# A change to a kernel

A Trainium2 kernel in Tile for eight cores. Each change is traced through the code before it is run; then its result is given, and at the end why.

## The inputs

From the reference program:

~~~python
D_MODEL = 1024
BATCH = 1
SEQ = 1024
DEPTH = 1
GMLP_WIDTH = D_MODEL
GMLP_GROUPS = 8
GMLP_GROUP_DIM = GMLP_WIDTH // GMLP_GROUPS
GMLP_CHUNK = 128
HGRN_HEADS = 8
HGRN_DK = 128
HGRN_DV = D_MODEL // HGRN_HEADS
HGRN_KEY_WIDTH = HGRN_HEADS * HGRN_DK
HGRN_VAL_WIDTH = HGRN_HEADS * HGRN_DV
HGRN_CHUNK = 64
HGRN_SCALE = HGRN_DK ** -0.5
N_BRANCHES = 2
D_FF = -(-(8 * D_MODEL) // (3 * 256)) * 256
IN_SIZES = (GMLP_WIDTH, GMLP_WIDTH, HGRN_KEY_WIDTH, HGRN_KEY_WIDTH,
            HGRN_VAL_WIDTH, HGRN_VAL_WIDTH, D_MODEL, D_MODEL)
IN_WIDTH = sum(IN_SIZES)
NORM_EPS = 1e-6
kernel_name = "gmlp_hgrn2_gated_hybrid_block"
_drawn_inputs = setup_float32
def setup_float32(seed: int = 0) -> dict:
    key = jax.random.key(0)
    ks = jax.random.split(key, 16)
    f32 = jnp.float32
    def normal(k, shape, scale):
        return jax.random.normal(k, shape, f32) * scale
    return {
        "x": normal(ks[0], (BATCH, SEQ, D_MODEL), 1.0),
        "norm_mix_g": 1.0 + normal(ks[1], (DEPTH, D_MODEL), 0.05),
        "w_in": normal(ks[2], (DEPTH, D_MODEL, IN_WIDTH), D_MODEL ** -0.5),
        "gmlp_ln_g": 1.0 + normal(ks[3], (DEPTH, GMLP_WIDTH), 0.05),
        "gmlp_ln_b": normal(ks[4], (DEPTH, GMLP_WIDTH), 0.02),
        "gmlp_w_s": normal(ks[5], (DEPTH, GMLP_GROUPS, GMLP_CHUNK, GMLP_CHUNK), GMLP_CHUNK ** -0.5),
        "gmlp_b_s": 1.0 + normal(ks[6], (DEPTH, GMLP_GROUPS, GMLP_CHUNK), 0.1),
        "hgrn_lb_table": normal(ks[7], (DEPTH + 1, HGRN_KEY_WIDTH), 0.5),
        "hgrn_norm_g": 1.0 + normal(ks[8], (DEPTH, HGRN_DV * HGRN_HEADS), 0.05),
        "w_branch_a": normal(ks[9], (DEPTH, GMLP_WIDTH, D_MODEL), GMLP_WIDTH ** -0.5),
        "w_branch_b": normal(ks[10], (DEPTH, HGRN_VAL_WIDTH, D_MODEL), HGRN_VAL_WIDTH ** -0.5),
        "w_out": normal(ks[11], (DEPTH, D_MODEL, D_MODEL), D_MODEL ** -0.5),
        "norm_ffn_g": 1.0 + normal(ks[12], (DEPTH, D_MODEL), 0.05),
        "w_gate_up": normal(ks[13], (DEPTH, D_MODEL, 2 * D_FF), D_MODEL ** -0.5),
        "w_down": normal(ks[14], (DEPTH, D_FF, D_MODEL), D_FF ** -0.5),
        "norm_final_g": 1.0 + normal(ks[15], (D_MODEL,), 0.05),
    }
def setup_float32(seed=0):
    import zlib
    import numpy as np
    out = dict(_drawn_inputs(seed))
    spreads = {}
    factors = {'gmlp_ln_g': 4.974,
     'gmlp_ln_b': 24.535,
     'hgrn_norm_g': 3.755,
     'gmlp_b_s': 2.959,
     'norm_ffn_g': 2.784}
    for name, (base, spread) in spreads.items():
        noise = np.random.default_rng([zlib.crc32(name.encode()), seed]).standard_normal(out[name].shape)
        drawn = base * np.exp(spread * noise) if base else spread * noise
        out[name] = __import__('jax').numpy.asarray(drawn.astype(out[name].dtype))
    for name, factor in factors.items():
        out[name] = (out[name] * factor).astype(out[name].dtype)
    return out
def setup_inputs():
    return {k: jnp.asarray(v).astype(jnp.bfloat16) for k, v in setup_float32(0).items()}
~~~

## The kernel

This version passes the check below.

~~~python
import math
import concourse.bass as bass
import concourse.tile as tile
from concourse import mybir
from concourse.kernels.custom_comms.operand import get_peer_info
from concourse.libnrt import PhysicalAddress, logical_to_physical_core_id
F32 = mybir.dt.float32
BF16 = mybir.dt.bfloat16
ACTF = mybir.ActivationFunctionType
ALU = mybir.AluOpType
ALL = ("core_a", "core_b", "hbm")
EPS = 1e-6
S, D, P = 1024, 1024, 128
NT = S // P
KO = D // P
DFF = 2816
NB = 11
OWN_FIRST = 3
def rank_pa(arm, r):
    base = arm.logical - arm.logical % 8
    return PhysicalAddress.from_phys(logical_to_physical_core_id(base + r, arm.node_id_4), node_id=arm.node_id_4)
def input_shard_spec():
    return {
        "gmlp_ln_g": (None, ALL),
        "gmlp_ln_b": (None, ALL),
        "gmlp_w_s": (None, ALL, None, None),
        "gmlp_b_s": (None, ALL, None),
        "hgrn_lb_table": (None, ALL),
        "hgrn_norm_g": (None, ALL),
        "w_down": (None, "hbm", None),
    }
def kernel(tc, ins, outs):
    nc = tc.nc
    out = outs[0]
    x = ins["x"][0]
    w_in = ins["w_in"][0].rearrange("(ko p) (j h c) -> p ko j h c", p=P, j=8, h=8)
    wa_d = ins["w_branch_a"][0].rearrange("(ko p) n -> p ko n", p=P)
    wb_d = ins["w_branch_b"][0].rearrange("(ko p) n -> p ko n", p=P)
    wo_d = ins["w_out"][0].rearrange("(ko p) n -> p ko n", p=P)
    gu_d = ins["w_gate_up"][0].rearrange("(ko p) (t m n) -> p ko t m n", p=P, t=2, m=2)
    dn_d = ins["w_down"][0].rearrange("(j p) n -> p j n", p=P)
    pid = nc.sync.partition_id()
    par = pid & 1
    def after(inst, on):
        tc.add_manual_dep(inst.ins, on.ins.name,
                          mybir.DependencyInfo(mybir.DependencyClass.Sync, mybir.DependencyReason.DATA),
                          reason="keep the DMA queues short around exchanges")
    from contextlib import ExitStack
    with ExitStack() as es:
        cst = es.enter_context(tc.sbuf_pool(name="cst", bufs=1))
        wts = es.enter_context(tc.sbuf_pool(name="wts", bufs=1))
        big = es.enter_context(tc.sbuf_pool(name="big", bufs=1))
        pmm = es.enter_context(tc.psum_pool(name="pmm", bufs=1))
        def mm_ps(shape=(P, 512), dt=F32, name="mm"):
            return pmm.tile(list(shape), dt, name=name, tag="mm", bufs=4)
        def tp_ps(shape=(P, 1024), dt=BF16, name="tp"):
            return pmm.tile(list(shape), dt, name=name, tag="tp", bufs=2)
        def sm_ps(shape=(P, 512), dt=F32, name="sm"):
            return pmm.tile(list(shape), dt, name=name, tag="sm", bufs=2)
        def q8(shape, name):
            return big.tile(list(shape), BF16, name=name, tag="q8", bufs=6)
        st_mine = cst.tile([P, NT, 2], F32, name="st_mine")
        st_all = cst.tile([P, 8, NT, 2], F32, name="st_all")
        gt_mine = cst.tile([P, 8, 256], BF16, name="gt_mine")
        gt_all = cst.tile([P, 8, 256], BF16, name="gt_all")
        aT_mine = cst.tile([P, 8, P], BF16, name="aT_mine")
        aT_all = cst.tile([P, 8, P], BF16, name="aT_all")
        oT_mine = cst.tile([P, 8, P], BF16, name="oT_mine")
        oT_all = cst.tile([P, 8, P], BF16, name="oT_all")
        es1 = ExitStack()
        s1 = es1.enter_context(tc.sbuf_pool(name="s1", bufs=1))
        cc = es1.enter_context(
            tc.collective(
                replica_groups=[list(range(8))],
                shared_outs=[st_all[:], gt_all[:], aT_all[:], oT_all[:]],
                sems=4,
            )
        )
        s_st, s_gt, s_a, s_o = cc.sems
        x_d = x.rearrange("(i p) d -> i p d", p=P)
        xq = [q8((P, 4, D), f"xq{h}") for h in range(2)]
        wq = [q8((P, KO, 4, P), f"wq{h}") for h in range(2)]
        xT = [q8((P, KO, 512), f"xT{h}") for h in range(2)]
        xts = [xq[i // 4][:, i % 4, :] for i in range(NT)]
        PARTS = [3, 2, 0, 5, 1, 4, 6, 7]
        def wslot(slot):
            return wq[slot // 4][:, :, slot % 4, :]
        def load_x(i):
            return nc.sync.dma_start(out=xts[i], in_=x_d[i])
        def load_w(slot):
            return nc.sync.dma_start(
                out=wslot(slot),
                in_=w_in[:, :, PARTS[slot], bass.ds(pid, 1), :].rearrange("p ko o c -> p ko (o c)"),
            )
        vec = cst.tile([32, P], BF16, name="vec")
        nc.vector.memset(vec[:], 0.0)
        warm = cst.tile([P, 512], BF16, name="warm")
        nc.vector.memset(warm[:], 0.0)
        nc.scalar.dma_start(out=vec[0:8, :], in_=ins["norm_mix_g"].rearrange("o (k c) -> (o k) c", c=P))
        nc.scalar.dma_start(out=vec[8:16, :], in_=ins["norm_ffn_g"].rearrange("o (k c) -> (o k) c", c=P))
        nc.scalar.dma_start(out=vec[16:17, :], in_=ins["gmlp_ln_g"][:, :])
        nc.scalar.dma_start(out=vec[17:18, :], in_=ins["hgrn_norm_g"][:, :])
        nc.scalar.dma_start(out=vec[18:20, :], in_=ins["hgrn_lb_table"][:, :])
        for i in range(0, 4):
            load_x(i)
        load_w(0)
        load_w(1)
        for i in range(4, 8):
            load_x(i)
        load_w(4)
        load_w(5)
        bsr = cst.tile([1, P], BF16, name="bsr")
        nc.sync.dma_start(out=bsr[:], in_=ins["gmlp_b_s"][0])
        wsr = cst.tile([P, P], BF16, name="wsr")
        nc.sync.dma_start(out=wsr[:], in_=ins["gmlp_w_s"][0, 0])
        lnb = cst.tile([P, P], BF16, name="lnb")
        nc.sync.dma_start(out=lnb[:], in_=ins["gmlp_ln_b"][0:1, :].to_broadcast([P, P]))
        loads = [load_w(2), load_w(3), load_w(6), load_w(7)]
        def load(out, in_, depth=3):
            d = nc.sync.dma_start(out=out, in_=in_)
            after(d, loads[-depth])
            loads.append(d)
            return d
        wa, wb, wo = [wts.tile([P, KO, D], BF16, name=nm) for nm in ("wa", "wb", "wo")]
        for t, src in ((wa, wa_d), (wb, wb_d), (wo, wo_d)):
            for h in range(4):
                load(t[:, h * 2 : h * 2 + 2, :], src[:, h * 2 : h * 2 + 2, :])
        xown = cst.tile([P, D], BF16, name="xown")
        load(xown[:], x.rearrange("(i p) d -> p i d", p=P)[:, bass.ds(pid, 1), :].rearrange("p o d -> p (o d)"))
        fing = cst.tile([P, D], BF16, name="fing")
        load(fing[:], ins["norm_final_g"].rearrange("(o d) -> o d", o=1).to_broadcast([P, D]))
        ident = cst.tile([P, P], BF16, name="ident")
        nc.gpsimd.memset(ident[:], 0.0)
        nc.gpsimd.affine_select(out=ident[:], in_=ident[:], pattern=[[-1, P]], compare_op=ALU.not_equal,
                                fill=1.0, base=0, channel_multiplier=1)
        wps_ = sm_ps()
        for _ in range(9):
            nc.tensor.matmul(wps_[:], lhsT=warm[:, 0:P], rhs=warm[:], start=True, stop=True)
        dum = cst.tile([P, 1], F32, name="dum")
        nc.scalar.activation(dum[:], warm[:, 0:1], ACTF.Gelu_apprx_tanh)
        mhalf = cst.tile([P, NT], F32, name="mhalf")
        nc.gpsimd.memset(mhalf[:], -0.5)
        def rsqrt(out_t, ms):
            n = out_t.shape[1]
            nc.gpsimd.tensor_scalar(out=out_t[:], in0=ms[:], scalar1=EPS, scalar2=None, op0=ALU.add)
            nc.gpsimd.tensor_tensor(out=out_t[:], in0=out_t[:], in1=mhalf[:, 0:n], op=ALU.pow)
        def norm_x(i, evac):
            sq = s1.tile([P, D], BF16, name="sq", tag="xs", bufs=3)
            ss = s1.tile([P, 1], F32, name="ss", bufs=3)
            nc.scalar.activation(sq[:], xts[i], ACTF.Square, scale=1.0 / 32.0, accum_out=ss[:])
            r = s1.tile([P, 1], F32, name="r", bufs=3)
            rsqrt(r, ss)
            xs = s1.tile([P, D], BF16, name="xs", tag="xs", bufs=3)
            nc.vector.tensor_scalar(out=xs[:], in0=xts[i], scalar1=r[:], scalar2=None, op0=ALU.mult)
            tp = tp_ps((P, KO, P))
            for k in range(KO):
                nc.tensor.transpose(tp[:, k, :], xs[:, k * P : (k + 1) * P], ident[:])
            dst = xT[i // 4][:, :, (i % 4) * P : (i % 4 + 1) * P]
            if evac == "v":
                nc.vector.tensor_copy(out=dst, in_=tp[:])
            else:
                nc.scalar.copy(out=dst, in_=tp[:])
        norm_x(0, "v")
        vps = sm_ps((P, 32), BF16)
        nc.tensor.transpose(vps[:], vec[:], ident[0:32, 0:32])
        vt = cst.tile([P, 32], F32, name="vt")
        nc.vector.tensor_copy(out=vt[:], in_=vps[:])
        g_mix, g_ffn = vt[:, 0:8], vt[:, 8:16]
        ln_g = vt[:, 16:17]
        def fold(slot, eng=None):
            w = wslot(slot)
            (eng or nc.gpsimd).tensor_tensor(out=w, in0=w, in1=g_mix.unsqueeze(2).to_broadcast([P, KO, P]), op=ALU.mult)
        norm_x(1, "a")
        norm_x(2, "v")
        fold(0)
        norm_x(3, "v")
        fold(1)
        hg05 = cst.tile([P, 1], F32, name="hg05")
        nc.vector.tensor_scalar(out=hg05[:], in0=vt[:, 17:18], scalar1=0.5, scalar2=None, op0=ALU.mult)
        dl = cst.tile([P, 1], F32, name="dl")
        nc.vector.tensor_sub(out=dl[:], in0=vt[:, 18:19], in1=vt[:, 19:20])
        thl = cst.tile([P, 1], F32, name="thl")
        nc.scalar.activation(thl[:], dl[:], ACTF.Tanh, scale=0.5)
        lb = cst.tile([P, 1], F32, name="lb")
        nc.vector.tensor_scalar(out=lb[:], in0=thl[:], scalar1=0.5, scalar2=0.5, op0=ALU.mult, op1=ALU.add)
        c1 = cst.tile([P, 1], F32, name="c1")
        nc.vector.tensor_scalar(out=c1[:], in0=lb[:], scalar1=-0.5, scalar2=0.5, op0=ALU.mult, op1=ALU.add)
        c0 = cst.tile([P, 1], F32, name="c0")
        nc.vector.tensor_add(out=c0[:], in0=lb[:], in1=c1[:])
        nc1 = cst.tile([P, 1], F32, name="nc1")
        nc.vector.tensor_scalar(out=nc1[:], in0=c1[:], scalar1=-1.0, scalar2=None, op0=ALU.mult)
        epst = cst.tile([P, 1], F32, name="epst")
        nc.vector.memset(epst[:], EPS)
        lnsc = cst.tile([P, 1], F32, name="lnsc")
        nc.vector.memset(lnsc[:], -0.5 * math.log(128.0))
        th = s1.tile([P, S], F32, name="th")
        qs = s1.tile([P, S], F32, name="qs")
        uT = s1.tile([P, S], BF16, name="uT")
        gs = s1.tile([P, S], BF16, name="gs")
        vg = s1.tile([P, NT, P], BF16, name="vg")
        iv = s1.tile([P, NT, P], BF16, name="iv")
        bst = s1.tile([P, NT, 6], F32, name="bst")
        def projT(slot, h):
            ps = mm_ps()
            for k in range(KO):
                nc.tensor.matmul(ps[:], lhsT=wslot(slot)[:, k, :], rhs=xT[h][:, k, :],
                                 start=(k == 0), stop=(k == KO - 1))
            return ps
        def f_half(h):
            ps = projT(0, h)
            nc.scalar.activation(th[:, h * 512 : h * 512 + 512], ps[:], ACTF.Tanh, scale=0.5)
        def q_half(h):
            ps = projT(1, h)
            nc.vector.tensor_copy(out=qs[:, h * 512 : h * 512 + 512], in_=ps[:])
        def u_half(h):
            ps = projT(2, h)
            nc.scalar.activation(uT[:, h * 512 : h * 512 + 512], ps[:], ACTF.Gelu_apprx_tanh)
        def g_half(h):
            ps = projT(3, h)
            thg = s1.tile([P, 512], F32, name="thg")
            nc.scalar.activation(thg[:], ps[:], ACTF.Tanh, scale=0.5)
            nc.vector.scalar_tensor_tensor(out=gs[:, h * 512 : h * 512 + 512], in0=thg[:], scalar=1.0, in1=ps[:],
                                           op0=ALU.add, op1=ALU.mult)
        def rows(c2, s0):
            ps = mm_ps((P, 2, 256))
            for e in range(2):
                c = 2 * c2 + e
                for k in range(KO):
                    nc.tensor.matmul(ps[:, e, :], lhsT=xT[c // 4][:, k, (c % 4) * P : (c % 4 + 1) * P],
                                     rhs=wq[1][:, k, s0 : s0 + 2, :],
                                     start=(k == 0), stop=(k == KO - 1))
            return ps
        def vi_evac(c2, ps):
            nc.scalar.activation(vg[:, 2 * c2 : 2 * c2 + 2, :], ps[:, :, 0:128], ACTF.Gelu_apprx_tanh)
            for e in range(2):
                c = 2 * c2 + e
                nc.vector.bn_stats(out=bst[:, c, :], in_=vg[:, c, :])
                nc.vector.bn_aggr(out=st_mine[:, c, :], in_=bst[:, c, :])
        def iv_evac(c2, ps):
            nc.vector.tensor_copy(out=iv[:, 2 * c2 : 2 * c2 + 2, :], in_=ps[:, :, 128:256])
        f_half(0)
        norm_x(4, "v")
        norm_x(5, "a")
        q_half(0)
        fold(4)
        fold(5)
        norm_x(6, "v")
        norm_x(7, "v")
        vi0 = rows(0, 0)
        iv_evac(0, vi0)
        vi_evac(0, vi0)
        f_half(1)
        q_half(1)
        fold(2)
        fold(3)
        vis = [vi0] + [rows(c2, 0) for c2 in range(1, 4)]
        rst = cst.tile([P, 8, 64], F32, name="rst")
        nc.gpsimd.memset(rst[:], 1.0)
        nc.gpsimd.memset(rst[:, :, 0:1], 0.0)
        ones = cst.tile([P, P], BF16, name="ones")
        nc.gpsimd.memset(ones[:], 1.0)
        A = s1.tile([P, 16, 64], F32, name="A")
        Dm = s1.tile([P, 16, 64], F32, name="Dm")
        qin = s1.tile([P, S], BF16, name="qin")
        kin = s1.tile([P, S], BF16, name="kin")
        kT = s1.tile([P, NT, P], BF16, name="kT")
        lfs, kks = [], []
        for h in range(2):
            lf = s1.tile([P, 512], F32, name="lf", bufs=2)
            nc.scalar.activation(lf[:], th[:, h * 512 : h * 512 + 512], ACTF.Ln, scale=c1[:], bias=c0[:])
            lfs.append(lf)
        for h in range(2):
            sl = slice(h * 512, (h + 1) * 512)
            c8 = slice(h * 8, h * 8 + 8)
            nc.vector.tensor_tensor_scan(out=A[:, c8, :].rearrange("p a b -> p (a b)"),
                                         data0=rst[:].rearrange("p a b -> p (a b)"),
                                         data1=lfs[h][:], initial=0.0, op0=ALU.mult, op1=ALU.add)
            nc.vector.tensor_tensor(out=Dm[:, c8, :], in0=A[:, c8, :],
                                    in1=A[:, c8, 31:32].to_broadcast([P, 8, 64]), op=ALU.subtract)
            kk = s1.tile([P, 512], F32, name="kk", bufs=2)
            nc.vector.tensor_scalar(out=kk[:], in0=th[:, sl], scalar1=nc1[:], scalar2=c1[:],
                                    op0=ALU.mult, op1=ALU.add)
            dmf = Dm[:, c8, :].rearrange("p a b -> p (a b)")
            E2 = s1.tile([P, 512], F32, name="E2")
            nc.scalar.activation(E2[:], dmf, ACTF.Exp, scale=-1.0)
            E1 = s1.tile([P, 512], F32, name="E1")
            nc.scalar.activation(E1[:], dmf, ACTF.Exp, bias=lnsc[:])
            nc.vector.tensor_tensor(out=kin[:, sl], in0=kk[:], in1=E2[:], op=ALU.mult)
            nc.vector.tensor_tensor(out=qin[:, sl], in0=qs[:, sl], in1=E1[:], op=ALU.mult)
        gexp = cst.tile([P, 16], F32, name="gexp")
        nc.vector.tensor_copy(out=gexp[:], in_=Dm[:, :, 63])
        nc.vector.tensor_add(out=gexp[:, 0:15], in0=gexp[:, 0:15], in1=A[:, 1:16, 31])
        gl = cst.tile([P, 16], F32, name="gl")
        nc.scalar.activation(gl[:], gexp[:], ACTF.Exp)
        for c2 in range(1, 4):
            iv_evac(c2, vis[c2])
            vi_evac(c2, vis[c2])
        inc = cc.remote_dma_broadcast_einops(
            st_all[:].rearrange("p r c s -> p r (c s)"), st_mine[:].rearrange("p c s -> p (c s)"),
            remote_sem=s_st, repeat="R p c -> S p R c")
        cc.wait_inc(s_st, inc, acquire=[st_all[:]])
        wps = tp_ps((P, P))
        nc.tensor.transpose(wps[:], wsr[:], ident[:])
        wsT0 = cst.tile([P, P], BF16, name="wsT0")
        nc.scalar.copy(out=wsT0[:], in_=wps[:])
        wsT = cst.tile([P, P], BF16, name="wsT")
        nc.gpsimd.affine_select(out=wsT[:], in_=wsT0[:], pattern=[[1, P]], compare_op=ALU.is_ge,
                                fill=0.0, base=0, channel_multiplier=-1)
        msk_f = cst.tile([P, P], F32, name="msk_f")
        nc.gpsimd.memset(msk_f[:], 1.0)
        nc.gpsimd.affine_select(out=msk_f[:], in_=msk_f[:], pattern=[[1, P]], compare_op=ALU.is_ge,
                                fill=0.0, base=0, channel_multiplier=-1)
        nc.gpsimd.memset(msk_f[0:64, 64:128], 0.0)
        msk = cst.tile([P, 4, P], mybir.dt.uint8, name="msk")
        for i in range(4):
            nc.gpsimd.tensor_copy(out=msk[:, i, :], in_=msk_f[:])
        scT = [cst.tile([P, 4, P], BF16, name=f"scT{h}") for h in range(2)]
        nc.gpsimd.memset(scT[0][:], 0.0)
        nc.gpsimd.memset(scT[1][:], 0.0)
        fold(6)
        fold(7)
        for h in range(2):
            tp = tp_ps((P, 4, P))
            for c in range(4):
                t0 = (h * 4 + c) * P
                nc.tensor.transpose(tp[:, c, :], kin[:, t0 : t0 + P], ident[:])
            nc.scalar.copy(out=kT[:, h * 4 : h * 4 + 4, :], in_=tp[:])
        Us = [None] * 16
        state = [None]
        def p_mm(g):
            pp = [sm_ps((P, 4, P)) for _ in range(2)]
            for c in range(8 * g, min(8 * g + 8, 15)):
                b, r0 = c // 2, (c % 2) * 64
                nc.tensor.matmul(pp[c % 2][:, b % 4, :], lhsT=kT[r0 : r0 + 64, b, :], rhs=iv[r0 : r0 + 64, b, :],
                                 start=True, stop=True)
            return pp
        def chain(g, pp):
            for c in range(8 * g, min(8 * g + 8, 15)):
                pc = pp[c % 2][:, (c // 2) % 4, :]
                Vn = s1.tile([P, P], F32, name="V", bufs=4)
                if state[0] is None:
                    nc.vector.tensor_copy(out=Vn[:], in_=pc)
                else:
                    nc.vector.scalar_tensor_tensor(out=Vn[:], in0=state[0][:], scalar=gl[:, c - 1 : c],
                                                   in1=pc, op0=ALU.mult, op1=ALU.add)
                state[0] = Vn
                U = s1.tile([P, P], BF16, name="U", bufs=15)
                if c % 2 == 0:
                    nc.scalar.activation(U[:], Vn[:], ACTF.Copy, scale=gl[:, c : c + 1])
                else:
                    nc.gpsimd.tensor_scalar(out=U[:], in0=Vn[:], scalar1=gl[:, c : c + 1], scalar2=None, op0=ALU.mult)
                Us[c + 1] = U
        def scores(h):
            sc = mm_ps((P, 4, P))
            for c in range(4):
                t0 = (h * 4 + c) * P
                nc.tensor.matmul(sc[:, c, :], lhsT=kin[:, t0 : t0 + P], rhs=qin[:, t0 : t0 + P],
                                 start=True, stop=True)
            nc.vector.copy_predicated(out=scT[h][:], mask=msk[:], data=sc[:])
        def o_mm(h):
            ops = mm_ps((P, 4, P))
            for c in range(4):
                b = h * 4 + c
                nc.tensor.matmul(ops[:, c, :], lhsT=iv[:, b, :], rhs=scT[h][:, c, :], start=True, stop=False)
                for e in range(2):
                    ch = 2 * b + e
                    if ch == 0:
                        continue
                    nc.tensor.matmul(ops[:, c, e * 64 : e * 64 + 64], lhsT=Us[ch][:],
                                     rhs=qin[:, ch * 64 : ch * 64 + 64], start=False, stop=(e == 1))
            o2 = s1.tile([P, 512], BF16, name="o2", bufs=2)
            nc.scalar.activation(o2[:], ops[:].rearrange("p a b -> p (a b)"), ACTF.Square)
            return ops, o2
        p0 = p_mm(0)
        u_half(0)
        chain(0, p0)
        scores(0)
        u_half(1)
        p1 = p_mm(1)
        chain(1, p1)
        g_half(0)
        scores(1)
        o0 = o_mm(0)
        cps = tp_ps((P, P), F32)
        nc.tensor.matmul(cps[:], lhsT=lnb[:], rhs=wsT[:], start=True, stop=False)
        nc.tensor.matmul(cps[:], lhsT=ones[0:1, :], rhs=bsr[:], start=False, stop=True)
        Cc = cst.tile([P, 1, P], F32, name="Cc")
        nc.scalar.copy(out=Cc[:, 0, :], in_=cps[:])
        m2 = s1.tile([P, 8, NT], F32, name="m2")
        nc.gpsimd.tensor_tensor(out=m2[:], in0=st_all[:, :, :, 0], in1=st_all[:, :, :, 0], op=ALU.mult)
        nc.gpsimd.tensor_tensor(out=m2[:], in0=m2[:], in1=st_all[:, :, :, 1], op=ALU.add)
        mu = s1.tile([P, NT], F32, name="mu")
        nc.vector.reduce_sum(out=mu[:], in_=st_all[:, :, :, 0].rearrange("p r c -> p c r"), axis=mybir.AxisListType.X)
        ex = s1.tile([P, NT], F32, name="ex")
        nc.vector.reduce_sum(out=ex[:], in_=m2[:].rearrange("p r c -> p c r"), axis=mybir.AxisListType.X)
        nc.vector.tensor_scalar(out=mu[:], in0=mu[:], scalar1=0.125, scalar2=None, op0=ALU.mult)
        mm_ = s1.tile([P, NT], F32, name="mm_")
        nc.vector.tensor_mul(out=mm_[:], in0=mu[:], in1=mu[:])
        var = s1.tile([P, NT], F32, name="var")
        nc.vector.scalar_tensor_tensor(out=var[:], in0=ex[:], scalar=0.125, in1=mm_[:], op0=ALU.mult, op1=ALU.subtract)
        nc.vector.tensor_scalar(out=var[:], in0=var[:], scalar1=0.0, scalar2=None, op0=ALU.max)
        rv = s1.tile([P, NT], F32, name="rv")
        rsqrt(rv, var)
        g_half(1)
        o1 = o_mm(1)
        for h in range(2):
            sl = slice(h * 512, (h + 1) * 512)
            mx = mm_ps((P, 4, P))
            for c in range(4):
                b = h * 4 + c
                vl = s1.tile([P, P], BF16, name="vl", bufs=4)
                nc.vector.tensor_scalar(out=vl[:], in0=vg[:, b, :], scalar1=mu[:, b : b + 1], scalar2=rv[:, b : b + 1],
                                        op0=ALU.subtract, op1=ALU.mult)
                nc.tensor.matmul(mx[:, c, :], lhsT=vl[:], rhs=wsT[:], start=True, stop=True)
            t1 = s1.tile([P, 4, P], F32, name="t1", tag="kk", bufs=2)
            nc.vector.scalar_tensor_tensor(out=t1[:], in0=mx[:], scalar=ln_g, in1=Cc[:].to_broadcast([P, 4, P]),
                                           op0=ALU.mult, op1=ALU.add)
            nc.vector.tensor_tensor(out=aT_mine[:, h * 4 : h * 4 + 4, :],
                                    in0=t1[:], in1=uT[:, sl].rearrange("p (a b) -> p a b", a=4), op=ALU.mult)
        inc = cc.remote_dma_broadcast_einops(aT_all[:], aT_mine[:], remote_sem=s_a, rearrange="R p S c -> S p R c")
        cc.wait_inc(s_a, inc, acquire=[aT_all[:]])
        gts = [rows(0, 2)]
        ssbs = []
        for h in range(2):
            ssb = sm_ps()
            nc.tensor.matmul(ssb[:], lhsT=ones[:], rhs=(o0, o1)[h][1][:], start=True, stop=True)
            ssbs.append(ssb)
        for h in range(2):
            sl = slice(h * 512, (h + 1) * 512)
            lt = s1.tile([P, 512], F32, name="lt", tag="E1")
            nc.scalar.activation(lt[:], ssbs[h][:], ACTF.Ln, scale=1.0 / P, bias=epst[:])
            rs = s1.tile([P, 512], F32, name="rs", tag="E2")
            nc.scalar.activation(rs[:], lt[:], ACTF.Exp, scale=-0.5)
            on = s1.tile([P, 512], F32, name="on", tag="lf", bufs=2)
            nc.vector.tensor_tensor(out=on[:], in0=(o0, o1)[h][0][:].rearrange("p a b -> p (a b)"), in1=rs[:], op=ALU.mult)
            nc.vector.scalar_tensor_tensor(out=oT_mine[:, h * 4 : h * 4 + 4, :].rearrange("p a b -> p (a b)"),
                                           in0=on[:], scalar=hg05[:], in1=gs[:, sl], op0=ALU.mult, op1=ALU.mult)
        inc = cc.remote_dma_broadcast_einops(oT_all[:], oT_mine[:], remote_sem=s_o, rearrange="R p S c -> S p R c")
        o_sent = cc.last_trigger
        cc.wait_inc(s_o, inc, acquire=[oT_all[:]])
        nc.scalar.activation(dum[:], epst[:], ACTF.Silu)
        for c2 in range(4):
            if c2:
                gts.append(rows(c2, 2))
            thgt = s1.tile([P, 512], F32, name="thgt", bufs=2)
            nc.scalar.activation(thgt[:], gts[c2][:].rearrange("p a b -> p (a b)"), ACTF.Tanh, scale=0.5)
            nc.vector.tensor_scalar(out=gt_mine[:, 2 * c2 : 2 * c2 + 2, :].rearrange("p a b -> p (a b)"), in0=thgt[:],
                                    scalar1=0.5, scalar2=0.5, op0=ALU.mult, op1=ALU.add)
        inc = cc.remote_dma_broadcast_einops(gt_all[:], gt_mine[:], remote_sem=s_gt, rearrange="R p S c -> S p R c")
        cc.wait_inc(s_gt, inc, acquire=[gt_all[:]])
        es1.close()
        fp = es.enter_context(tc.sbuf_pool(name="fp", bufs=1, reuse_waits="tile"))
        dn = fp.tile([P, NB, D], BF16, name="dn")
        gus = []
        for j in range(6):
            n = 256 if j < 5 else 128
            t = q8((P, KO, 2, n), f"gu{j}")
            for kh in range(2):
                ks = slice(kh * 4, kh * 4 + 4)
                for tt in range(2):
                    d = load(t[:, ks, tt, :],
                             gu_d[:, ks, tt, bass.ds(par, 1), j * 256 : j * 256 + n].rearrange("p k m n -> p k (m n)"), 6)
                    if j == 0 and kh == 0 and tt == 0:
                        after(d, o_sent)
            gus.append(t)
        hT2 = fp.tile([P, 2, KO, P], BF16, name="hT2")
        r2bc = fp.tile([P, 2, P], F32, name="r2bc")
        part = fp.tile([P, D], BF16, name="part")
        part_in = fp.tile([P, D], BF16, name="part_in")
        y_mine = fp.tile([P, D], BF16, name="y_mine")
        y_all = fp.tile([P, 8, D], BF16, name="y_all")
        nc.gpsimd.memset(y_all[:], 0.0)
        cc = es.enter_context(tc.collective(
            replica_groups=[list(range(8))],
            shared_outs=[hT2[:], r2bc[:], part_in[:], y_all[:]], sems=11))
        s_h, s_r, s_p = cc.sems[0:3]
        s_y = cc.sems[3:]
        def peer_send(pairs, sems):
            for arm in tc.SwitchCoreId([mybir.EngineType.Pool]):
                inf = get_peer_info(arm.pa, rank_pa(arm, arm.logical % 8 ^ 1))
                for (o, i), sem in zip(pairs, sems):
                    cc.remote_dma(o, i, remote_sem=sem, pid=inf.peer_pid, routing_id=inf.peer_routing_id,
                                  dma_engine_mask=inf.peer_dma_mask)
            for (o, i), sem in zip(pairs, sems):
                cc.wait_inc(sem, 16, acquire=[o])
        mT = fp.tile([P, KO, P], BF16, name="mT")
        x2 = fp.tile([P, D], F32, name="x2")
        x2b = fp.tile([P, D], BF16, name="x2b")
        ident_f = fp.tile([P, P], F32, name="ident_f")
        nc.scalar.copy(out=ident_f[:], in_=ident[:])
        ones_f = fp.tile([P, P], F32, name="ones_f")
        nc.scalar.copy(out=ones_f[:], in_=ones[:])
        pas, pbs = [], []
        for h in range(2):
            pa = mm_ps()
            for r in range(8):
                nc.tensor.matmul(pa[:], lhsT=aT_all[:, r, :], rhs=wa[:, r, h * 512 : h * 512 + 512],
                                 start=(r == 0), stop=(r == 7))
            pas.append(pa)
        for h in range(2):
            pb = mm_ps()
            for r in range(8):
                nc.tensor.matmul(pb[:], lhsT=oT_all[:, r, :], rhs=wb[:, r, h * 512 : h * 512 + 512],
                                 start=(r == 0), stop=(r == 7))
            pbs.append(pb)
        mas = []
        for h in range(2):
            ma = fp.tile([P, 4, P], F32, name="ma", bufs=2)
            nc.vector.tensor_tensor(out=ma[:], in0=pas[h][:].rearrange("p (a b) -> p a b", a=4),
                                    in1=gt_all[:, h * 4 : h * 4 + 4, 0:128], op=ALU.mult)
            mas.append(ma)
        for h in range(2):
            mb = fp.tile([P, 4, P], F32, name="mb")
            nc.vector.tensor_tensor(out=mb[:], in0=pbs[h][:].rearrange("p (a b) -> p a b", a=4),
                                    in1=gt_all[:, h * 4 : h * 4 + 4, 128:256], op=ALU.mult)
            mg = fp.tile([P, 4, P], BF16, name="mg", bufs=2)
            nc.vector.tensor_tensor(out=mg[:], in0=mas[h][:], in1=mb[:], op=ALU.add)
            tp = tp_ps((P, 4, P))
            for c in range(4):
                nc.tensor.transpose(tp[:, c, :], mg[:, c, :], ident[:])
            nc.scalar.copy(out=mT[:, h * 4 : h * 4 + 4, :], in_=tp[:])
        pos = [mm_ps(), mm_ps()]
        for kh in range(2):
            for h in range(2):
                for k in range(kh * 4, kh * 4 + 4):
                    nc.tensor.matmul(pos[h][:], lhsT=mT[:, k, :], rhs=wo[:, k, h * 512 : h * 512 + 512],
                                     start=(k == 0), stop=(k == 7))
        ss2 = fp.tile([P, 2], F32, name="ss2")
        for h in range(2):
            sl = slice(h * 512, (h + 1) * 512)
            nc.vector.tensor_tensor(out=x2b[:, sl], in0=pos[h][:], in1=xown[:, sl], op=ALU.add)
            tp = tp_ps((P, 4, P))
            for c in range(4):
                nc.tensor.transpose(tp[:, c, :], x2b[:, h * 512 + c * P : h * 512 + (c + 1) * P], ident[:])
            nc.vector.tensor_tensor(out=x2[:, sl], in0=pos[h][:], in1=xown[:, sl], op=ALU.add)
            nc.vector.tensor_tensor(out=hT2[:, 0, h * 4 : h * 4 + 4, :], in0=tp[:],
                                    in1=g_ffn[:, h * 4 : h * 4 + 4].unsqueeze(2).to_broadcast([P, 4, P]), op=ALU.mult)
            sq = fp.tile([P, 512], BF16, name="sq2")
            nc.scalar.activation(sq[:], x2[:, sl], ACTF.Square, scale=1.0 / 32.0, accum_out=ss2[:, h : h + 1])
        r2 = fp.tile([P, 1], F32, name="r2")
        nc.gpsimd.tensor_tensor(out=r2[:], in0=ss2[:, 0:1], in1=ss2[:, 1:2], op=ALU.add)
        rsqrt(r2, r2)
        diag = fp.tile([P, P], F32, name="diag")
        nc.vector.tensor_scalar(out=diag[:], in0=ident_f[:], scalar1=r2[:], scalar2=None, op0=ALU.mult)
        peer_send([(hT2[:, 1], hT2[:, 0])], [s_h])
        ffT = fp.tile([P, NB, 2, P], BF16, name="ffT")
        def gu_mm(ps, j, sides):
            w = gus[j // 2]
            o = (j % 2) * P
            for tt in range(2):
                for k in range(KO):
                    nc.tensor.matmul(ps[:, tt, sides, :], lhsT=w[:, k, tt, o : o + P], rhs=hT2[:, sides, k, :],
                                     start=(k == 0), stop=(k == KO - 1))
        def gu_evac(ps, j, sides):
            n = sides.stop - sides.start
            tg = fp.tile([P, 2, P], F32, name="tg", bufs=2)
            nc.vector.tensor_tensor(out=tg[:, 0:n], in0=ps[:, 0, sides, :], in1=r2bc[:, sides, :], op=ALU.mult)
            nc.scalar.activation(tg[:, 0:n], tg[:, 0:n], ACTF.Silu)
            tu = fp.tile([P, 2, P], F32, name="tu", bufs=2)
            nc.vector.tensor_tensor(out=tu[:, 0:n], in0=ps[:, 1, sides, :], in1=r2bc[:, sides, :], op=ALU.mult)
            return nc.vector.tensor_tensor(out=ffT[:, j, sides, :], in0=tu[:, 0:n], in1=tg[:, 0:n], op=ALU.mult)
        own, peer, both = slice(0, 1), slice(1, 2), slice(0, 2)
        early = [mm_ps((P, 2, 2, P)) for _ in range(OWN_FIRST)]
        for j in range(OWN_FIRST):
            gu_mm(early[j], j, own)
            if j == 0:
                rps = sm_ps((P, P))
                nc.tensor.matmul(rps[:], lhsT=ones_f[:], rhs=diag[:], start=True, stop=True)
                nc.scalar.copy(out=r2bc[:, 0, :], in_=rps[:])
                peer_send([(r2bc[:, 1], r2bc[:, 0])], [s_r])
            own_done = gu_evac(early[j], j, own)
            if j == 0:
                for jj in range(NB):
                    d = load(dn[:, jj, :], dn_d[:, jj, :], 4)
                    if jj == 0:
                        after(d, own_done)
        for j in range(OWN_FIRST):
            gu_mm(early[j], j, peer)
            gu_evac(early[j], j, peer)
        for j in range(OWN_FIRST, NB):
            ps = mm_ps((P, 2, 2, P))
            gu_mm(ps, j, both)
            gu_evac(ps, j, both)
        pacc = [tp_ps((P, 512), F32) for _ in range(2)]
        for js in (range(0, 9), range(9, NB)):
            for h in range(2):
                for j in js:
                    nc.tensor.matmul(pacc[h][:], lhsT=ffT[:, j, 1, :], rhs=dn[:, j, h * 512 : h * 512 + 512],
                                     start=(j == 0), stop=(j == NB - 1))
        nc.scalar.copy(out=part[:, 0:512], in_=pacc[0][:])
        nc.vector.tensor_copy(out=part[:, 512:1024], in_=pacc[1][:])
        peer_send([(part_in[:], part[:])], [s_p])
        acc = [sm_ps() for _ in range(2)]
        for h in range(2):
            for j in range(NB):
                nc.tensor.matmul(acc[h][:], lhsT=ffT[:, j, 0, :], rhs=dn[:, j, h * 512 : h * 512 + 512],
                                 start=(j == 0), stop=(j == NB - 1))
        nc.gpsimd.tensor_tensor(out=x2[:], in0=x2[:], in1=part_in[:], op=ALU.add)
        ss3 = fp.tile([P, 2], F32, name="ss3")
        x3 = x2
        xg = fp.tile([P, 512], F32, name="xg")
        for h in range(2):
            sl = slice(h * 512, (h + 1) * 512)
            nc.vector.tensor_tensor(out=x3[:, sl], in0=acc[h][:], in1=x2[:, sl], op=ALU.add)
            sq = fp.tile([P, 512], BF16, name="sq2")
            nc.scalar.activation(sq[:], x3[:, sl], ACTF.Square, scale=1.0 / 32.0, accum_out=ss3[:, h : h + 1])
            if h == 0:
                nc.vector.tensor_tensor(out=xg[:], in0=x3[:, sl], in1=fing[:, sl], op=ALU.mult)
        r3 = fp.tile([P, 1], F32, name="r3")
        nc.gpsimd.tensor_tensor(out=r3[:], in0=ss3[:, 0:1], in1=ss3[:, 1:2], op=ALU.add)
        rsqrt(r3, r3)
        nc.scalar.activation(y_mine[:, 0:512], xg[:], ACTF.Copy, scale=r3[:])
        nc.vector.scalar_tensor_tensor(out=y_mine[:, 512:1024], in0=x3[:, 512:1024], scalar=r3[:], in1=fing[:, 512:1024],
                                       op0=ALU.mult, op1=ALU.mult)
        for arm in tc.SwitchCoreId([mybir.EngineType.Pool]):
            me = arm.logical % 8
            if me != 0:
                inf = get_peer_info(arm.pa, rank_pa(arm, 0))
                cc.remote_dma(y_all[:, me, :], y_mine[:], remote_sem=s_y[me], pid=inf.peer_pid,
                              routing_id=inf.peer_routing_id, dma_engine_mask=inf.peer_dma_mask)
            else:
                for r in range(1, 8):
                    n = bin(get_peer_info(rank_pa(arm, r), arm.pa).peer_dma_mask).count("1")
                    cc.wait_inc(s_y[r], n, acquire=[y_all[:, r, :]])
        od = out[0].rearrange("(r p) d -> r p d", p=P)
        nc.sync.dma_start(out=od[0], in_=y_mine[:])
        for r in range(1, 8):
            nc.sync.dma_start(out=od[r], in_=y_all[:, r, :])
~~~

## The check

Each version is built for the chip and then run in the instruction-level simulator with its race detector on. The run must end, and the outputs must be finite and agree with the reference within bounds. A version can fail by a data race, a semaphore race, a deadlock, NaN or inf, wrong values, a read of memory that it has not written, or a refusal by the build. The simulator fills memory that was never written with NaN and refuses most reads of bytes that still belong to an earlier tile. Tile gives a tile its slot at its first write; tiles of one tag take their slots in the order in which the code first writes them, while other ready work may be reordered; a deadlock over slots is found when the kernel is built.

## Change 1, to the kernel above

~~~diff
--- before.py
+++ after.py
@@ -67,6 +67,8 @@
         aT_all = cst.tile([P, 8, P], BF16, name="aT_all")
         oT_mine = cst.tile([P, 8, P], BF16, name="oT_mine")
         oT_all = cst.tile([P, 8, P], BF16, name="oT_all")
+        ET = mybir.EngineType
+        es.enter_context(tc.manual_schedule(engines={ET.PE, ET.Activation, ET.DVE, ET.Pool}))
         es1 = ExitStack()
         s1 = es1.enter_context(tc.sbuf_pool(name="s1", bufs=1))
         cc = es1.enter_context(
@@ -96,17 +98,19 @@
         nc.vector.memset(vec[:], 0.0)
         warm = cst.tile([P, 512], BF16, name="warm")
         nc.vector.memset(warm[:], 0.0)
-        nc.scalar.dma_start(out=vec[0:8, :], in_=ins["norm_mix_g"].rearrange("o (k c) -> (o k) c", c=P))
-        nc.scalar.dma_start(out=vec[8:16, :], in_=ins["norm_ffn_g"].rearrange("o (k c) -> (o k) c", c=P))
-        nc.scalar.dma_start(out=vec[16:17, :], in_=ins["gmlp_ln_g"][:, :])
-        nc.scalar.dma_start(out=vec[17:18, :], in_=ins["hgrn_norm_g"][:, :])
-        nc.scalar.dma_start(out=vec[18:20, :], in_=ins["hgrn_lb_table"][:, :])
         for i in range(0, 4):
             load_x(i)
+        nc.sync.dma_start(out=vec[0:8, :], in_=ins["norm_mix_g"].rearrange("o (k c) -> (o k) c", c=P))
         load_w(0)
+        nc.sync.dma_start(out=vec[18:20, :], in_=ins["hgrn_lb_table"][:, :])
+        nc.sync.dma_start(out=vec[8:16, :], in_=ins["norm_ffn_g"].rearrange("o (k c) -> (o k) c", c=P))
+        nc.sync.dma_start(out=vec[16:17, :], in_=ins["gmlp_ln_g"][:, :])
+        nc.sync.dma_start(out=vec[17:18, :], in_=ins["hgrn_norm_g"][:, :])
+        load_x(4)
+        load_x(5)
         load_w(1)
-        for i in range(4, 8):
-            load_x(i)
+        load_x(6)
+        load_x(7)
         load_w(4)
         load_w(5)
         bsr = cst.tile([1, P], BF16, name="bsr")
@@ -137,7 +141,7 @@
         for _ in range(9):
             nc.tensor.matmul(wps_[:], lhsT=warm[:, 0:P], rhs=warm[:], start=True, stop=True)
         dum = cst.tile([P, 1], F32, name="dum")
-        nc.scalar.activation(dum[:], warm[:, 0:1], ACTF.Gelu_apprx_tanh)
+        nc.scalar.activation(dum[:], warm[:, 0:1], ACTF.Tanh)
         mhalf = cst.tile([P, NT], F32, name="mhalf")
         nc.gpsimd.memset(mhalf[:], -0.5)
         def rsqrt(out_t, ms):
@@ -160,21 +164,44 @@
                 nc.vector.tensor_copy(out=dst, in_=tp[:])
             else:
                 nc.scalar.copy(out=dst, in_=tp[:])
-        norm_x(0, "v")
+        def norm_a(i):
+            sq = s1.tile([P, D], BF16, name="sq", tag="xs", bufs=4)
+            ss = s1.tile([P, 1], F32, name="ss", bufs=3)
+            nc.scalar.activation(sq[:], xts[i], ACTF.Square, scale=1.0 / 32.0, accum_out=ss[:])
+            r = s1.tile([P, 1], F32, name="r", bufs=3)
+            rsqrt(r, ss)
+            xs = s1.tile([P, D], BF16, name="xs", tag="xs", bufs=4)
+            nc.vector.tensor_scalar(out=xs[:], in0=xts[i], scalar1=r[:], scalar2=None, op0=ALU.mult)
+            return xs
+        def norm_t(i, xs):
+            tp = tp_ps((P, KO, P))
+            for k in range(KO):
+                nc.tensor.transpose(tp[:, k, :], xs[:, k * P : (k + 1) * P], ident[:])
+            return tp
+        def norm_e(i, tp):
+            nc.vector.tensor_copy(out=xT[i // 4][:, :, (i % 4) * P : (i % 4 + 1) * P], in_=tp[:])
+        def fold(slot, eng=None):
+            w = wslot(slot)
+            (eng or nc.gpsimd).tensor_tensor(out=w, in0=w, in1=g_mix.unsqueeze(2).to_broadcast([P, KO, P]), op=ALU.mult)
+        xs0 = norm_a(0)
+        t0_ = norm_t(0, xs0)
+        xs1 = norm_a(1)
+        norm_e(0, t0_)
+        t1_ = norm_t(1, xs1)
+        xs2 = norm_a(2)
+        norm_e(1, t1_)
+        t2_ = norm_t(2, xs2)
         vps = sm_ps((P, 32), BF16)
         nc.tensor.transpose(vps[:], vec[:], ident[0:32, 0:32])
         vt = cst.tile([P, 32], F32, name="vt")
         nc.vector.tensor_copy(out=vt[:], in_=vps[:])
         g_mix, g_ffn = vt[:, 0:8], vt[:, 8:16]
         ln_g = vt[:, 16:17]
-        def fold(slot, eng=None):
-            w = wslot(slot)
-            (eng or nc.gpsimd).tensor_tensor(out=w, in0=w, in1=g_mix.unsqueeze(2).to_broadcast([P, KO, P]), op=ALU.mult)
-        norm_x(1, "a")
-        norm_x(2, "v")
-        fold(0)
-        norm_x(3, "v")
-        fold(1)
+        xs3 = norm_a(3)
+        norm_e(2, t2_)
+        t3_ = norm_t(3, xs3)
+        fold(0, nc.vector)
+        norm_e(3, t3_)
         hg05 = cst.tile([P, 1], F32, name="hg05")
         nc.vector.tensor_scalar(out=hg05[:], in0=vt[:, 17:18], scalar1=0.5, scalar2=None, op0=ALU.mult)
         dl = cst.tile([P, 1], F32, name="dl")
@@ -238,27 +265,33 @@
                 nc.vector.bn_aggr(out=st_mine[:, c, :], in_=bst[:, c, :])
         def iv_evac(c2, ps):
             nc.vector.tensor_copy(out=iv[:, 2 * c2 : 2 * c2 + 2, :], in_=ps[:, :, 128:256])
+        xs4 = norm_a(4)
         f_half(0)
-        norm_x(4, "v")
-        norm_x(5, "a")
+        t4_ = norm_t(4, xs4)
+        xs5 = norm_a(5)
+        norm_e(4, t4_)
+        t5_ = norm_t(5, xs5)
+        fold(1, nc.vector)
+        norm_e(5, t5_)
         q_half(0)
+        xs6 = norm_a(6)
+        t6_ = norm_t(6, xs6)
+        xs7 = norm_a(7)
+        norm_e(6, t6_)
+        t7_ = norm_t(7, xs7)
+        norm_e(7, t7_)
         fold(4)
         fold(5)
-        norm_x(6, "v")
-        norm_x(7, "v")
-        vi0 = rows(0, 0)
-        iv_evac(0, vi0)
-        vi_evac(0, vi0)
         f_half(1)
         q_half(1)
-        fold(2)
-        fold(3)
-        vis = [vi0] + [rows(c2, 0) for c2 in range(1, 4)]
+        vis = [rows(c2, 0) for c2 in range(4)]
         rst = cst.tile([P, 8, 64], F32, name="rst")
         nc.gpsimd.memset(rst[:], 1.0)
         nc.gpsimd.memset(rst[:, :, 0:1], 0.0)
         ones = cst.tile([P, P], BF16, name="ones")
         nc.gpsimd.memset(ones[:], 1.0)
+        fold(2)
+        fold(3)
         A = s1.tile([P, 16, 64], F32, name="A")
         Dm = s1.tile([P, 16, 64], F32, name="Dm")
         qin = s1.tile([P, S], BF16, name="qin")
@@ -269,31 +302,39 @@
             lf = s1.tile([P, 512], F32, name="lf", bufs=2)
             nc.scalar.activation(lf[:], th[:, h * 512 : h * 512 + 512], ACTF.Ln, scale=c1[:], bias=c0[:])
             lfs.append(lf)
-        for h in range(2):
-            sl = slice(h * 512, (h + 1) * 512)
+        kks = []
+        for h in range(2):
+            kk = s1.tile([P, 512], F32, name="kk", bufs=2)
+            nc.vector.tensor_scalar(out=kk[:], in0=th[:, h * 512 : h * 512 + 512], scalar1=nc1[:], scalar2=c1[:],
+                                    op0=ALU.mult, op1=ALU.add)
+            kks.append(kk)
+        es_ = []
+        for h in range(2):
             c8 = slice(h * 8, h * 8 + 8)
             nc.vector.tensor_tensor_scan(out=A[:, c8, :].rearrange("p a b -> p (a b)"),
                                          data0=rst[:].rearrange("p a b -> p (a b)"),
                                          data1=lfs[h][:], initial=0.0, op0=ALU.mult, op1=ALU.add)
             nc.vector.tensor_tensor(out=Dm[:, c8, :], in0=A[:, c8, :],
                                     in1=A[:, c8, 31:32].to_broadcast([P, 8, 64]), op=ALU.subtract)
-            kk = s1.tile([P, 512], F32, name="kk", bufs=2)
-            nc.vector.tensor_scalar(out=kk[:], in0=th[:, sl], scalar1=nc1[:], scalar2=c1[:],
-                                    op0=ALU.mult, op1=ALU.add)
+            iv_evac(h, vis[h])
             dmf = Dm[:, c8, :].rearrange("p a b -> p (a b)")
-            E2 = s1.tile([P, 512], F32, name="E2")
+            E2 = s1.tile([P, 512], F32, name="E2", bufs=2)
             nc.scalar.activation(E2[:], dmf, ACTF.Exp, scale=-1.0)
-            E1 = s1.tile([P, 512], F32, name="E1")
+            E1 = s1.tile([P, 512], F32, name="E1", bufs=2)
             nc.scalar.activation(E1[:], dmf, ACTF.Exp, bias=lnsc[:])
-            nc.vector.tensor_tensor(out=kin[:, sl], in0=kk[:], in1=E2[:], op=ALU.mult)
-            nc.vector.tensor_tensor(out=qin[:, sl], in0=qs[:, sl], in1=E1[:], op=ALU.mult)
+            es_.append((E1, E2))
         gexp = cst.tile([P, 16], F32, name="gexp")
         nc.vector.tensor_copy(out=gexp[:], in_=Dm[:, :, 63])
         nc.vector.tensor_add(out=gexp[:, 0:15], in0=gexp[:, 0:15], in1=A[:, 1:16, 31])
         gl = cst.tile([P, 16], F32, name="gl")
         nc.scalar.activation(gl[:], gexp[:], ACTF.Exp)
-        for c2 in range(1, 4):
-            iv_evac(c2, vis[c2])
+        for h in range(2):
+            sl = slice(h * 512, (h + 1) * 512)
+            nc.vector.tensor_tensor(out=kin[:, sl], in0=kks[h][:], in1=es_[h][1][:], op=ALU.mult)
+            nc.vector.tensor_tensor(out=qin[:, sl], in0=qs[:, sl], in1=es_[h][0][:], op=ALU.mult)
+        for c2 in range(4):
+            if c2 >= 2:
+                iv_evac(c2, vis[c2])
             vi_evac(c2, vis[c2])
         inc = cc.remote_dma_broadcast_einops(
             st_all[:].rearrange("p r c s -> p r (c s)"), st_mine[:].rearrange("p c s -> p (c s)"),
@@ -380,7 +421,6 @@
         chain(1, p1)
         g_half(0)
         scores(1)
-        o0 = o_mm(0)
         cps = tp_ps((P, P), F32)
         nc.tensor.matmul(cps[:], lhsT=lnb[:], rhs=wsT[:], start=True, stop=False)
         nc.tensor.matmul(cps[:], lhsT=ones[0:1, :], rhs=bsr[:], start=False, stop=True)
@@ -402,6 +442,8 @@
         rv = s1.tile([P, NT], F32, name="rv")
         rsqrt(rv, var)
         g_half(1)
+        nc.scalar.activation(dum[:], epst[:], ACTF.Ln)
+        o0 = o_mm(0)
         o1 = o_mm(1)
         for h in range(2):
             sl = slice(h * 512, (h + 1) * 512)
@@ -420,17 +462,17 @@
         inc = cc.remote_dma_broadcast_einops(aT_all[:], aT_mine[:], remote_sem=s_a, rearrange="R p S c -> S p R c")
         cc.wait_inc(s_a, inc, acquire=[aT_all[:]])
         gts = [rows(0, 2)]
-        ssbs = []
+        lts = []
         for h in range(2):
             ssb = sm_ps()
             nc.tensor.matmul(ssb[:], lhsT=ones[:], rhs=(o0, o1)[h][1][:], start=True, stop=True)
-            ssbs.append(ssb)
+            lt = s1.tile([P, 512], F32, name="lt", tag="E1", bufs=2)
+            nc.scalar.activation(lt[:], ssb[:], ACTF.Ln, scale=1.0 / P, bias=epst[:])
+            lts.append(lt)
         for h in range(2):
             sl = slice(h * 512, (h + 1) * 512)
-            lt = s1.tile([P, 512], F32, name="lt", tag="E1")
-            nc.scalar.activation(lt[:], ssbs[h][:], ACTF.Ln, scale=1.0 / P, bias=epst[:])
-            rs = s1.tile([P, 512], F32, name="rs", tag="E2")
-            nc.scalar.activation(rs[:], lt[:], ACTF.Exp, scale=-0.5)
+            rs = s1.tile([P, 512], F32, name="rs", tag="E2", bufs=2)
+            nc.scalar.activation(rs[:], lts[h][:], ACTF.Exp, scale=-0.5)
             on = s1.tile([P, 512], F32, name="on", tag="lf", bufs=2)
             nc.vector.tensor_tensor(out=on[:], in0=(o0, o1)[h][0][:].rearrange("p a b -> p (a b)"), in1=rs[:], op=ALU.mult)
             nc.vector.scalar_tensor_tensor(out=oT_mine[:, h * 4 : h * 4 + 4, :].rearrange("p a b -> p (a b)"),
@@ -438,7 +480,6 @@
         inc = cc.remote_dma_broadcast_einops(oT_all[:], oT_mine[:], remote_sem=s_o, rearrange="R p S c -> S p R c")
         o_sent = cc.last_trigger
         cc.wait_inc(s_o, inc, acquire=[oT_all[:]])
-        nc.scalar.activation(dum[:], epst[:], ACTF.Silu)
         for c2 in range(4):
             if c2:
                 gts.append(rows(c2, 2))
@@ -446,6 +487,7 @@
             nc.scalar.activation(thgt[:], gts[c2][:].rearrange("p a b -> p (a b)"), ACTF.Tanh, scale=0.5)
             nc.vector.tensor_scalar(out=gt_mine[:, 2 * c2 : 2 * c2 + 2, :].rearrange("p a b -> p (a b)"), in0=thgt[:],
                                     scalar1=0.5, scalar2=0.5, op0=ALU.mult, op1=ALU.add)
+        nc.scalar.activation(dum[:], epst[:], ACTF.Silu)
         inc = cc.remote_dma_broadcast_einops(gt_all[:], gt_mine[:], remote_sem=s_gt, rearrange="R p S c -> S p R c")
         cc.wait_inc(s_gt, inc, acquire=[gt_all[:]])
         es1.close()
@@ -469,7 +511,6 @@
         part_in = fp.tile([P, D], BF16, name="part_in")
         y_mine = fp.tile([P, D], BF16, name="y_mine")
         y_all = fp.tile([P, 8, D], BF16, name="y_all")
-        nc.gpsimd.memset(y_all[:], 0.0)
         cc = es.enter_context(tc.collective(
             replica_groups=[list(range(8))],
             shared_outs=[hT2[:], r2bc[:], part_in[:], y_all[:]], sems=11))
~~~

### Trace

1. Hunks in order.
(a) `tc.manual_schedule` over PE, Activation, DVE and Pool.
(b) The `vec` loads move from the scalar to the sync queue, and the x/w load order changes.
(c) `dum` preload becomes Tanh.
(d) `norm_x` is split into `norm_a/norm_t/norm_e`; tag "xs" goes to 4 bufs; folds 0 and 1 go to vector.
(e) Projections are reordered; `vis` is four rows tiles.
(f) The `kk`, `E1`, `E2` loops are split, with E tags at 2 bufs.
(g) `o0 = o_mm(0)` moves after `g_half(1)`, and a dum Ln is added.
(h) The `lts` loop replaces `ssbs`.
(i) dum Silu moves.
(j) `nc.gpsimd.memset(y_all[:], 0.0)` is removed.

2. Hunk (a). With four engines held to written order, does any engine wait on something later on its own queue? The body of `manual_schedule` is not printed. It is taken here as written order per engine, and each following step tests that order.

3. Hunk (b). `vec` is memset on DVE before the five loads are traced, and the loads write rows 0:8, 18:20, 8:16, 16:17 and 17:18. Rows 20..31 stay zero. The transpose reads `vec[:]` after all five. Tile tracks the write-after-write and read-after-write, so the queue move changes only timing. `loads` still begins with slots 2, 3, 6 and 7, so `loads[-3]` and the first `load` resolve as before. Closed.

4. Hunk (c). `dum` is read nowhere. The table function affects only load time.

5. Hunk (d), tag "xs", 4 slots, under strict rotation: sq0→0, xs0→1, sq1→2, xs1→3, sq2→0, xs2→1. There the last needs xs0 read by `norm_t(0)`, which PE issues first. Middle trip: under strict rotation xs3 needs xs1, read by t1, already on PE before t3.
Tag "tp", 2 slots: t0, t1, then t2 needs e0. DVE order is xs0, xs1, e0, xs2, e1, vt copy, xs3, e2, fold0, e3. t2 needs xs2, which follows e0; t3 needs e1 and xs3. The vt copy needs `vps`, which PE issues after t2 and before t3. No cycle.
`g_mix` is assigned before `fold(0, nc.vector)` is called, and fold0 reads `vt` after its copy. The fold on DVE has two SBUF inputs, bf16 `w` and F32 `g_mix`, both starting at partition 0, so the Vector quadrant warning does not apply.

6. Hunk (e). ACT order: sq3, thl, sq4, f_half(0) Tanh, sq5. thl needs dl on DVE, and lb on DVE needs thl. dl precedes lb, so this settles. f_half(0) needs xT0 complete (e3) and fold0. t4 comes after projT(0,0) on PE and needs only xs4. q_half(0) needs fold1, placed before e5 on DVE. Last trip: t7 needs e5, which precedes e6 on DVE.
Tag "mm": f0, q0, f1, q1, then vis0..3 in the four slots those free. th copies are on ACT, qs copies on DVE, both issued before anything that needs `vis`. `fold(4)` and `fold(5)` precede `rows(c2, 0)`, which reads slots 4 and 5. Closed.

7. Hunk (f). kk tiles 0 and 1 are written from `th`, `nc1`, `c1`. The scan for h reads `lfs[h]`. E2 and E1 have two slots each and all four stay live until kin/qin. `es_[h][1]` is E2 and `es_[h][0]` is E1, from `(E1, E2)`, so kin = kk·E2 and qin = qs·E1 as before. gexp reads all of Dm and A after both trips. `iv_evac(h, vis[h])` covers 0 and 1, and the later loop covers 2 and 3; `vi_evac` runs for all four. DVE and ACT orders are consistent: E's need Dm only.

8. State loop on PE: p_mm(0), u0, scores0, u1, p_mm(1). p_mm(1) needs the two "sm" tiles of p_mm(0), freed by chain(0). chain(0) on DVE needs V predecessors and `gl`; U tiles are 15 for 15 chunks. Pool's odd U's come after its own stats exchange, whose wait depends on peers' sends, and those precede every wait. No cycle.

9. Hunk (g), question: with o0 and o1 live, do the mm slots run out? First writes: scores1, g1, o0, o1, mx0, mx1, gts0. o0 and o1 are released only by `on`, which needs `ssb`, and PE issues `ssb` after `gts0`. Under strict rotation gts0 would take o0's slot and PE would lock. The allocator is described as taking slots from a free pool: live are o0 and o1, the other two are free after g1 and scores1. mx0 and mx1 take them, and gts0 takes mx0's after `t1` reads it. t1 precedes `on` on DVE and needs nothing from gts0. On that description it closes.

10. Hunk (h). ssb0 and ssb1 use the "sm" slots freed by chain(1). lt has tag "E1" with 2 bufs and rs "E2" with 2; both earlier E's were consumed in step 7. Closed. Hunk (i): `dum` again has no reader, and Silu comes after the last Tanh.

11. Later part under written order. pas and pbs fill four mm slots, and pos needs pas freed by `ma`, which DVE does first. On Pool, `peer_send` of hT2 waits s_h; each peer sends before it waits. The r2bc send follows `rps` on PE, which needs only early[0]'s own side. No cycle.

12. Hunk (j), question: who else writes `y_all` before `nc.sync.dma_start(out=od[r], in_=y_all[:, r, :])`? That loop, r = 1..7, sits outside the `SwitchCoreId` arms, so every core runs it. Senders: for `me != 0`, `inf = get_peer_info(arm.pa, rank_pa(arm, 0))`, so every remote write lands in core 0.
Core 0: r = 1 gets core 1's block, r = 4 core 4's, r = 7 core 7's, each guarded by `cc.wait_inc(s_y[r], n, acquire=[y_all[:, r, :]])`. Good there.
Core 3: no core sends to it, its arm has no wait, and its own send writes core 0's memory. Its seven reads of `y_all[:, 1..7, :]`, 2048 bytes each per partition, find no writer. Before the change the Pool memset wrote all 16384 bytes on every core.

13. What do those bytes hold on cores 1..7? `fp` is opened after `es1.close()` with `reuse_waits="tile"`, so it reuses s1's space. y_all's bytes therefore hold old tiles of `s1`. Could the collective itself write them? Listing `y_all[:]` in `shared_outs` names a target; no printed line fills it. Whether the builder marks it as owned is not visible. hT2, r2bc and part_in are also unfilled there, but each of their halves is received on every core; y_all is the only one read where nothing arrives.

14. Forecast. The slot question at gts0 closes on free-pool allocation and is only a residual risk of a build deadlock. The unfilled y_all is met on every schedule on seven cores: the simulator would refuse a read of an earlier tile's bytes. The expected first failure is that read at the final stores.

Verdict before the run: it reads memory that it has not written, or goes out of bounds (chance of passing: 27 in 100).

### Result

The version read memory that it had not written, or went out of bounds.

~~~text
concourse.bass_interp.WorkerFailure: Worker process crashed during simulation: 3 (exit code 1), 4 (exit code 1)
Worker 3 raised RuntimeError: Attempt to read data for sbuf tensor y_all_947 (id: 178) accessed memory that's potentially conflicting with
- kin_494 (line 298, id: 87)
- kT_495 (line 299, id: 88)
(The other workers' errors are in this exception's `raised`, and on stderr.)
~~~

## Trying a fix

Steps 12 and 13 found this fault. Worker 3 reads `y_all_947` (id 178) in the `od[r]` stores, though core 2 receives no block. Its bytes still belong to `kin_494` and `kT_495`. A repair must write all of `y_all` on every core before the remote blocks arrive.

~~~diff
--- before.py
+++ after.py
@@ -512,4 +512,5 @@
         y_mine = fp.tile([P, D], BF16, name="y_mine")
         y_all = fp.tile([P, 8, D], BF16, name="y_all")
+        nc.gpsimd.memset(y_all[:], 0.0)
         cc = es.enter_context(tc.collective(
             replica_groups=[list(range(8))],
~~~

The memset writes all 8 blocks of 1024 bf16 elements on every core, takes over the bytes of old `s1` tiles, `kin` and `kT` among them, after their last uses, and stands before the second collective. Pool now holds written order, so it waits there for `s1` tiles, but their readers all precede it in the code. The build already passed without it. A race or wrong value hidden by the early refusal remains the main risk. Chance of passing: 84 in 100.

The patched version passed the check.

The run confirms that the memset cures the fault; the patched version was not run on a chip. It takes back only hunk (j) and gives up the saved Pool memset. "A repair must write all of `y_all` on every core" is too wide: the stores read blocks 1 to 7 only, and core 0 receives all seven. Clearing only those blocks on every core would do too. The other hunks passed together; no run tested one alone.

## Why change 1 failed

The rule is the check's: most reads of bytes that still belong to an earlier tile are refused, and the read by these stores was one. Before the change the memset took the slot and gave cores 1 to 7 zeros to store. The patched version does the same and passes, so the check evidently does not compare those rows with the reference. On a chip the failing version's read would likely return stale bytes into those uncompared rows (not run).

The trace in hindsight. The forecast was right. Step 12 decided it.
False words:
Step 7: "gexp reads all of Dm and A"; it reads column 63 of Dm and column 31 of A's chunks 1 to 15. "E's need Dm only"; E1 also takes `bias=lnsc[:]`.
Step 6: t4 "needs only xs4"; it also needs a "tp" slot, freed by e2.
Step 11: "On Pool, `peer_send` of hT2 waits s_h"; `cc.wait_inc` here executes nothing and itself holds no engine; this core's later uses of the `acquire` buffers wait. Step 8 likewise puts the wait of the stats exchange ahead of Pool's odd U's; `st_all` is first read at `m2`, after them.
Step 11: rps "needs only early[0]'s own side"; it reads `ones_f` and `diag`.
Step 13: "each of their halves is received"; half 0 of `hT2` and `r2bc` is written locally.
Guesses: step 2 (`manual_schedule`) and step 9 (free pool). The patched version passes with those lines, so no build deadlock arises.

To carry over. When a memset of a receive buffer is removed, list for each core who writes each slice that core later reads, because sends to one core leave the same buffer unwritten on the others.
